# A change to a kernel

A Trainium2 kernel in raw Bass. Each change is traced through the code before it is run; then its result is given, and at the end why.

## The inputs

From the reference program:

~~~python
D_MODEL = 1024
BATCH = 1
SEQ = 128
DEPTH = 2
DEC_BATCH = 1
DEC_SEQ = 128
PAST_LEN = 128
GRID_W = 64
MA_HEADS = 4
MA_DK = 128
MA_DV = 128
MA_CHUNK = 64
NA_HEADS = 8
NA_DH = 64
NA_KR_MAX = 8
NA_KC = 16
NA_QB = 16
NA_KB = NA_QB + NA_KC
CTX_QBLOCK = 128
HG_HEADS = 4
HG_DK = 128
HG_DV = 128
HG_CHUNK = 32
BRANCH_W = 512
MA_W = MA_HEADS * MA_DK
NA_W = NA_HEADS * NA_DH
HG_W = HG_HEADS * HG_DK
N_GROUPS = 4
EXP_PER_GROUP = 4
N_EXPERTS = N_GROUPS * EXP_PER_GROUP
TOP_K_INNER = 2
D_EXPERT = 512
ROPE_BASE = 10000.0
LN_EPS = 1e-5
RMS_EPS = 1e-6
DEEPNORM_ALPHA = (2 * DEPTH) ** 0.25
DEEPNORM_BETA = (8 * DEPTH) ** -0.25
IN_SIZES = (MA_W, MA_W, MA_HEADS * MA_DV, MA_HEADS * MA_DV,
            MA_HEADS, MA_HEADS, MA_HEADS, MA_HEADS,
            NA_W, NA_W, NA_W,
            HG_W, HG_W, HG_W, HG_HEADS * HG_DV, HG_HEADS * HG_DV,
            D_MODEL, D_MODEL, D_MODEL)
N_IN = sum(IN_SIZES)
kernel_name = "hybrid_mlstm_natten_hgrn2_hmoe_diffusion_step"
~~~

The reference program's inputs, by name, type and shape:

~~~text
x_prompt: float32 [1, 128, 1024]
x_sample: float32 [1, 128, 1024]
c: float32 [1, 1024]
cache_na_k: float32 [1, 2, 8, 128, 64]
cache_na_v: float32 [1, 2, 8, 128, 64]
state_mlstm_C: float32 [1, 2, 2, 4, 128, 128]
state_mlstm_n: float32 [1, 2, 2, 4, 128]
state_mlstm_m: float32 [1, 2, 2, 4]
state_hgrn: float32 [1, 2, 2, 4, 128, 128]
c_ctx: float32 [1024]
w_mod: float32 [2, 1024, 6144]
b_mod: float32 [2, 6144]
w_in: float32 [2, 1024, 9232]
b_in: float32 [2, 9232]
mlstm_fbias: float32 [2, 2, 4]
hgrn_lb_logits: float32 [2, 2, 512]
na_rpb: float32 [2, 8, 15, 31]
w_branch: float32 [2, 3, 512, 1024]
w_out: float32 [2, 1024, 1024]
ln_g: float32 [2, 2, 1024]
ln_b: float32 [2, 2, 1024]
w_rg: float32 [2, 1024, 4]
w_re: float32 [2, 1024, 16]
w_e1: float32 [2, 16, 1024, 512]
w_e3: float32 [2, 16, 1024, 512]
w_e2: float32 [2, 16, 512, 1024]
~~~

## The kernel

This version passes the check below. Parts that the changes do not touch are left out, as marked.

~~~python
from contextlib import ExitStack
import numpy as np
import concourse.bass as bass
from concourse import mybir
F32 = mybir.dt.float32
U8 = mybir.dt.uint8
I32 = mybir.dt.int32
ALU = mybir.AluOpType
ACT = mybir.ActivationFunctionType
X = mybir.AxisListType.X
P = 128
D = 1024
DEPTH = 2
G = 2
KT = D // P
W = 512
HEADS = 4
DK = 128
NAH, NAD = 8, 64
BT = W // P
NE = 16
FE = 512
GRID_W = 64
NEG = -1.0e30
TINY, LN_MAX = 1.0e-19, 1.0e19
LN_EPS, RMS_EPS = 1e-5, 1e-6
ALPHA = (2 * DEPTH) ** 0.25
QSCALE = DK ** -0.5
NSCALE = NAD ** -0.5
RING = 3
SLOT = KT * W
N_MOD, N_IN, N_BR, N_OUT = 12, 18, 3, 2
MOD_SLOT = list(range(N_MOD))
IN_SLOT = [N_MOD + c for c in range(N_IN)]
FIRST_EXPERT_SLOT = N_MOD + N_IN + N_BR + N_OUT
SLOTS = FIRST_EXPERT_SLOT + 3 * NE
CAP = P // 2
PASSES = G * P // CAP
STEPS = PASSES * NE
assert N_IN % RING == 0
CF_F, CF_B, CQ, CI, AQ, AK, AV, AO, BQ, BK, BV, CG = range(12)
CHUNK_COL = [3600, 4112, 4624, 5136, 0, 512, 1024, 1536, 2064, 2576, 3088, 5648] + [6160 + W * j for j in range(6)]
GATES_COL = 2048
GATE_BUF = [CF_F, CF_B, CQ, CI, AQ, AK]
LEVELS = [64, 32, 16, 8, 4, 2, 1]
NL = len(LEVELS)
EARLY_MOD = [[0, 2], [1, 3]]
MODS_AFTER = [dict(zip([2, 3, 5, 6, 7, 9, 10, 11, 13, 14, 15, 16], [(0, m) for m in range(4, N_MOD)] + [(1, m) for m in range(4)])),
              dict(zip([2, 4, 6, 8, 10, 12, 14, 16], [(1, m) for m in range(4, N_MOD)]))]
MOD_ADDS = [(0, m) for m in EARLY_MOD] + [(l, [m]) for after in MODS_AFTER for l, m in after.values()]
MROWS = 32
ZC = 2 * (N_MOD - 1)
SHIFT, SCALE, GATE = (0, 3), (1, 4), (2, 5)
def mod_row(vec, half_, g):
    return 2 * (2 * vec + half_) + g
def ring_order(l):
    order = []
    for c in range(N_IN):
        order.append(("in", l, c))
        if c in MODS_AFTER[l]:
            order.append(("mod",) + MODS_AFTER[l][c])
    order += [("branch", l, b) for b in range(N_BR)] + [("out", l, hf) for hf in range(N_OUT)]
    return [("none", l, i) for i in range(-len(order) % RING)] + order
RING_ORDER = [ring_order(l) for l in range(DEPTH)]
AT = [{item: i for i, item in enumerate(order)} for order in RING_ORDER]
FIRST_EXPERT = [len(order) for order in RING_ORDER]
BASE = [sum(n + PASSES * 3 * NE for n in FIRST_EXPERT[:l]) for l in range(DEPTH)]
AHEAD = 2
RING_BASE = [BASE[l] - AHEAD * l for l in range(DEPTH)]
EMPTY = [sum(item[0] == "none" for item in order) for order in RING_ORDER]
def stream_slot(kind, l, i):
    at = {"mod": MOD_SLOT, "in": IN_SLOT}.get(kind, list(range(N_MOD + N_IN + (N_BR if kind == "out" else 0), SLOTS)))
    return l * SLOTS + at[i]
def fields(sizes):
    at, out = 0, {}
    for name, n in sizes:
        out[name] = (at, n)
        at += n
    return out, at
CONST, N_CONST = fields([("ident", P), ("fold", MROWS), ("tri_f", P), ("tri_b", P), ("rest_f", P), ("rest_b", P),
# ... lines 81 to 83 left out
CONST_EARLY, CONST_USED = CONST["tri_f"][0], CONST["level_f"][0]
LDATA, N_LDATA = fields([("C0", 2 * W), ("S0", 2 * W), ("rpb", 2 * W), ("ck", W), ("cv", W), ("w_gates", KT * MROWS),
                         ("w_route", KT * MROWS), ("b_gates", 16), ("fbias", 8), ("n0", 8), ("m0", 16),
                         ("past", DEPTH), ("b_rows", W)])
BIG_LDATA = LDATA["b_rows"][0]
H_ROUNDS = []
# ... lines 90 to 93 left out
T_ROUNDS = [("gates", 0, 0), ("forget", 0, 0), ("cumsum", 0, 0)]
# ... lines 95 to 97 left out
    T_ROUNDS += [("gate", _g, 0)]
for _g in range(G):
    T_ROUNDS += [("na_turn", _g, 0)] + [("na_cache", _g, 0)] * (_g == 1)
    for _p in range(2):
        T_ROUNDS += [("na_scores", _g, _p), ("na_probs", _g, _p), ("na_out", _g, _p)]
NH, NT = len(H_ROUNDS), len(T_ROUNDS)
QUARTERS = 4 * N_IN
def ready_quarter(chunk, g):
    return 4 * chunk + 2 * g + 2
SPARE = {"prep": 2, "silu": 1, "state": 1, "norm_state": 2, "cumsum": 1, "max": 1, ("gate", 0): 1, ("decay", 1): 1, "na_scores": 1}
ROTATE_AT = 24
def plan(rounds, first, needs):
    at, q = [], first
    for r in rounds:
        q = max([q] + [ready_quarter(c, g) for c, g in needs(r)])
        at.append(q)
        q += 1 + SPARE.get(r[:2], SPARE.get(r[0], 0))
    return at
def h_needs(r):
    kind, g, _ = r
    return {"prep": [(CQ, g)], "out": [(CI, g)], "gate": [(CG, g)]}.get(kind, [])
def t_needs(r):
    kind, g, _ = r
    return {"turn": [(AK, g)], "read_f": [(AV, g)], "gate": [(AO, g)], "na_turn": [(BK, g)], "na_out": [(BV, g)]}.get(kind, [])
TURN_AT = QUARTERS - 4
LB_AT = 8
H_AT = plan(H_ROUNDS, 0, h_needs)
T_AT = plan(T_ROUNDS, 6, t_needs)
assert max(H_AT + T_AT) < TURN_AT and T_AT[0] <= LB_AT and ROTATE_AT >= ready_quarter(AK, 1) and LB_AT + 4 < H_AT[H_ROUNDS.index(("silu", 0, 0))]
assert all(ready_quarter(12 + j, 0) - 1 > (H_AT[-3] if j < 4 else T_AT[T_ROUNDS.index(("gate", 1, 0))]) for j in range(6))
def build(nc, dram, out):
    ctx = ExitStack()
    with ctx:
        def sb(name, shape, dt=F32):
            return ctx.enter_context(nc.sbuf_tensor(name, shape, dt))
        def sem(name):
            return ctx.enter_context(nc.semaphore(name))
# ... lines 135 to 148 left out
        row_mem = nc.dram_tensor("row_mem", (DEPTH, MROWS * W), F32, kind="Internal").ap()
# ... lines 150 to 154 left out
        K_F, Q_B, Q_F, K_B = range(4)
# ... lines 156 to 168 left out
        gate_b = [hbuf[:, 8 * W:12 * W].rearrange("p (a n) -> p a n", a=2 * G), spare]
        lnt = hbuf[:, 12 * W:13 * W]
# ... lines 171 to 194 left out
        sent = tbuf[:, 6 * W + 32:6 * W + 32 + G * NE].rearrange("p (g n) -> p g n", g=G)
        most = tbuf[:, 6 * W + 80:6 * W + 81]
# ... lines 197 to 200 left out
        def small(*shape):
            n = int(np.prod(shape))
            a = small_at[0]
            small_at[0] += n
            v = sm[:, a:a + n]
            if len(shape) == 2:
                v = v.rearrange("p (a b) -> p a b", a=shape[0])
            if len(shape) == 3:
                v = v.rearrange("p (a b c) -> p a b c", a=shape[0], b=shape[1])
            return v
# ... lines 211 to 228 left out
        bn6 = small(G, 2, 6)
# ... lines 230 to 238 left out
        psum = ctx.enter_context(nc.psum_tensor("psum", [P, 8, W], F32))
        PJ, EX, PP, T = 0, 2, 4, 6
        BRANCH = [AO, BQ, CG]
        TURNED = [T, PP, T]
        BR_BANK = [2, 0]
        Y_MOE = [(2, 3), (6, 7)]
        UP, XG, OUT = (0, 1), 4, 5
        MODS = 5
        def bank(b, n=1):
            return psum[:, b, :] if n == 1 else psum[:, b:b + n, :]
        def heads(ap):
            return ap.rearrange("p (h n) -> p h n", h=HEADS)
        def crossing(first, second, half, cols):
            base, step = qk[:, first, cols], (second - first) * W + half
            return bass.AP(base.tensor, base.offset, [base.ap[0], [2 * half, base.ap[1][1] // (2 * half)], [step, 2], [1, half]])
        def totals(half):
            if half == 1:
                return f_T
            at = 9 * W + 2 * (W - 2 * W // half)
            return hbuf[:, at:at + 2 * W // half].rearrange("p (d n) -> p d n", d=2)
        def widen(engine, arrays, half, side):
            v = qk[:, arrays, :].rearrange("p d (m s n) -> p d m s n", s=2, n=half)[:, :, :, side, :]
            other = totals(half).rearrange("p d (m s) -> p d m s", s=2)[:, :, :, 1 - side]
            return engine.tensor_tensor(v, v, other.unsqueeze(3).to_broadcast([P, 2, W // (2 * half), half]), ALU.mult)
        def over_heads(ap):
            return ap.unsqueeze(1).to_broadcast([P, HEADS, P])
        def over_cols(ap, n=P):
            return ap.unsqueeze(2).to_broadcast([P, 4, n])
        def c_(name):
            a, n = CONST[name]
            return const[:, a:a + n]
        def l_(name):
            a, n = LDATA[name]
            return ldata[:, a:a + n]
        ident = c_("ident")
        ones = c_("ones").to_broadcast([P, P])
        level_mask = c_("level_mask").bitcast(U8).rearrange("p (i n) -> p i n", i=NL)
        tri = [c_("tri_f"), c_("tri_b")]
        rest = [c_("rest_f"), c_("rest_b")]
# ... lines 278 to 298 left out
        slot_used = sem("slot_used")
        ln_loaded = sem("ln_loaded")
# ... lines 301 to 335 left out
        out_filled = sem("out_filled")
        ln_var = sem("ln_var")
        ln_rstd = sem("ln_rstd")
        rt_filled = sem("rt_filled")
        rt_half = sem("rt_half")
        rt_exp = sem("rt_exp")
        h2_turned = sem("h2_turned")
        h2_ready = sem("h2_ready")
        sent_ready = sem("sent_ready")
        ranked = sem("ranked")
        fullest_ready = sem("fullest_ready")
        rank_moved = sem("rank_moved")
        pick_ready = sem("pick_ready")
        gathered = sem("gathered")
        xg_ready = sem("xg_ready")
        up_exp = sem("up_exp")
        hid_ready = sem("hid_ready")
        hid_turned = sem("hid_turned")
        hidT_ready = sem("hidT_ready")
# ... lines 355 to 358 left out
        spread = sem("spread")
        dve_chain, pool_chain, act_chain = sem("dve_chain"), sem("pool_chain"), sem("act_chain")
        moe_chain = sem("moe_chain")
        dve_tick, pool_tick, act_tick, pe_tick, sp_tick = (sem(f"{n}_tick") for n in ("dve", "pool", "act", "pe", "sp"))
# ... lines 363 to 367 left out
        N_STATE = 4 * 16
        class Chain:
            def __init__(self, eng, s, per, index=0):
                self.eng, self.s, self.per, self.index, self.n = eng, s, per, index, 0
            def __call__(self, ins, alone=None):
                self.n += 1
                ins.then_inc(self.s, 1)
                self.eng.wait_ge(self.s, self.index * self.per + self.n)
                if alone is not None:
                    self.eng.sem_inc(alone, 1)
            def close(self):
                assert self.n <= self.per, (self.s, self.n)
                if self.n < self.per:
                    self.eng.sem_inc(self.s, self.per - self.n)
        def proj(l, c, g):
            return l * (2 * N_IN) + (2 * RING + 2 * c + g + 1)
        def added(l, m):
            return MOD_ADDS.index((l, [m])) + 1
        def all_added(l):
            return 2 + sum(len(after) for after in MODS_AFTER[:l + 1])
        def used(l, i):
            return BASE[l] + (RING + i + 1)
        def used_e(l, p, e, j):
            return p * (3 * NE) + e * 3 + (BASE[l] + RING + FIRST_EXPERT[l] + j + 1)
        def ring_e(l, j):
            return (RING_BASE[l] + FIRST_EXPERT[l] - AHEAD + j) % RING
        def arrived_e(l, p, e, j):
            return p * (NE * 16) + e * 16 + ((RING_BASE[l] + FIRST_EXPERT[l] - AHEAD + j) // RING + 1) * 16
        def step(l, p, e):
            return l * STEPS + p * NE + (e + 1)
        def credit(eng, counts):
            for s, per in counts:
                eng.sem_inc(s, per)
        PE_STEP = ((gathered, 1), (sel_turned, 1), (hid_turned, 1), (spread, 4))
        ACT_STEP = ((up_exp, 1), (selT_ready, 1), (hidT_ready, 1), (eout_ready, 1))
        DVE_STEP = ((pick_ready, 1), (sel_ready, 1), (xg_ready, 1), (hid_ready, 1), (moe_chain, 3))
        def skip(eng, l, counts):
            for s, per in counts:
                eng.wait_ge(s, (l * PASSES + 1) * (NE * per) + per)
                eng.sem_inc(s, (PASSES - 1) * NE * per)
        def fullest_expert(eng, l):
            eng.wait_ge(fullest_ready, l + 1)
            eng.sem_inc(ticks[eng], 1)
            return eng.value_load(fullest[0:1, 0:1], min_val=0, max_val=G * P)
        def further_passes(eng, n, one_pass, otherwise):
            with eng.If(n > CAP):
                with eng.Fori(1, PASSES) as p:
                    one_pass(p)
            with eng.Else():
                otherwise()
        def arrived(l, i):
            return ((RING_BASE[l] + i) // RING + 1) * 16
        N_HALF = {"forget": 2, "decay": 1, "gate": 1, "na_scores": 1}
        half_before = [sum(N_HALF.get(r[0], 0) for r in T_ROUNDS[:n]) for n in range(NT)]
        halves = sum(N_HALF.get(r[0], 0) for r in T_ROUNDS)
        def half(l, n, i=0):
            return l * halves + (half_before[n] + i + 1)
        def in_order(h_round, t_round, q):
            for n in range(NH):
                if H_AT[n] == q:
                    h_round(n)
            for n in range(NT):
                if T_AT[n] == q:
                    t_round(n)
        T_CHUNK = {(kind, g): c for g in range(G) for kind, c in (("turn", AK), ("read_f", AV), ("na_turn", BK), ("na_out", BV))}
        block = ctx.enter_context(nc.Block())
        @block.sync
        def _(sp):
            def load(l, i):
                kind, item_l, n = RING_ORDER[l][i]
                j = (RING_BASE[l] + i) % RING
                sp.wait_ge(slot_used, BASE[l] + (i + 1))
                if kind == "none":
                    sp.sem_inc(slot_loaded[j], 16)
                else:
                    sp.dma_start(ring[:, j, :], dram["stream"][stream_slot(kind, item_l, n)]).then_inc(slot_loaded[j], 16)
            def load_early(i):
                m = (EARLY_MOD[0] + EARLY_MOD[1])[i]
                sp.dma_start(early_slot[i], dram["stream"][stream_slot("mod", 0, m)]).then_inc(early_loaded[i], 16)
            def norm_and_gates(l, sub):
                r = mod_row(GATE[sub], 0, 0)
                sp.dma_start(lnb[sub], dram["ln"][l * 2 + sub]).then_inc(ln_loaded, 16)
                sp.wait_ge(rows_stored, l * 16 + 16)
                sp.dma_start(gate_b[sub].rearrange("p a n -> p (a n)"),
                             row_mem[l, r * W:(r + 2 * G) * W].unsqueeze(0).to_broadcast([P, 2 * G * W])).then_inc(ln_loaded, 16)
            def layer_data(l):
                sp.dma_start(ldata[:, :BIG_LDATA], dram["ldata"][l, :, :BIG_LDATA]).then_inc(ldata_loaded, 16)
            def bounds_data():
                sp.dma_start(lb_e, dram["lb_logits"]).then_inc(lb_loaded, 16)
# ... lines 457 to 464 left out
            for l in range(DEPTH):
# ... lines 466 to 494 left out
                def expert_slot(p, e, j, free):
                    r = ring_e(l, j)
                    sp.wait_ge(slot_used, used_e(l, p, e, free))
                    sp.dma_start(ring[:, r, :], dram["stream"][e * 3 + (l * SLOTS + FIRST_EXPERT_SLOT + j)]).then_inc(slot_loaded[r], 16)
                def first_pass():
                    expert_slot(0, 0, 2, 2 - RING - AHEAD)
                    expert_slot(0, 1, 0, 0 - RING - AHEAD)
                    expert_slot(0, 1, 1, 1 - RING - AHEAD)
                    expert_slot(0, 1, 2, 2 - RING)
                    with sp.Fori(2, NE) as e:
                        for j in range(3):
                            expert_slot(0, e, j, j - RING)
                def expert_pass(p):
                    with sp.Fori(0, NE) as e:
                        for j in range(3):
                            expert_slot(p, e, j, j - RING)
                def no_pass():
                    for j in range(3):
                        sp.wait_ge(slot_loaded[ring_e(l, j)], arrived_e(l, 1, -1, j))
                        sp.sem_inc(slot_loaded[ring_e(l, j)], (PASSES - 1) * 16 * NE)
# ... lines 515 to 524 left out
        def _(pe):
# ... lines 526 to 528 left out
            def slot(l, *item):
                i = AT[l][item]
                j = (RING_BASE[l] + i) % RING
                pe.wait_ge(slot_loaded[j], arrived(l, i))
                return ring[:, j, :].rearrange("p (k n) -> p k n", k=KT)
            def turn(b, src):
                for j in range(4):
                    mm = pe.transpose(psum[:, b, j * P:(j + 1) * P], src[:, j * P:(j + 1) * P], ident)
                return mm
            def turn_x(l, sub, g, at):
                pe.wait_ge(x_ready, l * 4 + (2 * sub + g + 1))
                for b in range(2):
                    turn(at + b, x[:, g, b * W:(b + 1) * W]).then_inc(xt_filled, 1)
            def x_turned(l, sub, g):
                pe.wait_ge(xt_read, l * 4 + (2 * sub + g + 1))
                pe.wait_ge(xt_read_act, l * 4 + (2 * sub + g + 1))
            def mod_products(w, m, b, start, stop):
                for k in range(KT):
                    j = k % 4
                    mm = pe.matmul(psum[MROWS * j:MROWS * (j + 1), b, :], scZ[:, k, ZC - 2 * m:ZC - 2 * m + MROWS], w[:, k, :],
                                   start=(start and k < 4), stop=(stop and k >= 4))
                return mm
            def early_mod(part):
                for i in range(2):
                    n = 2 * part + i
                    pe.wait_ge(early_loaded[n], 16)
                    mm = mod_products(early_slot[n].rearrange("p (k n) -> p k n", k=KT), EARLY_MOD[part][i], T, i == 0, i == 1)
                mm.then_inc(early_filled, 1)
                pe.wait_ge(ident_loaded, 16)
                pe.wait_ge(rows_added, part + 1)
                mod_columns([0], T + 1).then_inc(cols_filled, 1)
            def narrow(w, b):
                for k in range(KT):
                    j = k % 4
                    mm = pe.matmul(psum[MROWS * j:MROWS * (j + 1), b, 0:G * P], w[:, k, :], hT[:, k, :], start=(k < 4), stop=(k >= 4))
                return mm
            def narrow_tokens(n, b, at):
                for g in range(G):
                    mm = pe.matmul(psum[:, b, at + g * n:at + (g + 1) * n], parts[:, g * P:(g + 1) * P], fold[:, 0:n], start=True, stop=True)
                return mm
            def mod_columns(layers, b):
                for l in layers:
                    for j in range(4):
                        at = 4 * (l - layers[0]) + j
                        mm = pe.matmul(psum[:, b, at * MROWS:(at + 1) * MROWS], rows[:, l, j * P:(j + 1) * P], fold,
                                       start=True, stop=True)
                return mm
            for l in range(DEPTH):
# ... lines 577 to 693 left out
                def turn_branch(b):
                    for g in range(G):
                        for k in range(BT):
                            mm = pe.transpose(psum[:, TURNED[b] + k // 2, (k % 2) * 256 + g * P:(k % 2) * 256 + (g + 1) * P],
                                              ch[:, g, BRANCH[b], k * P:(k + 1) * P], ident)
                    mm.then_inc(br_turned, 1)
                def hold_clock(n):
                    for _ in range(n):
                        pe.matmul(bank(5), ident, const[:, 0:W], start=True, stop=True)
# ... lines 703 to 716 left out
                for q in ([0, 2, 1, 3] if l == 0 else [0, 1, 2, 3]) + list(range(4, QUARTERS)):
# ... lines 718 to 737 left out
                    if part:
                        mm.then_inc(slot_used if g else proj_filled, 1)
                    if q % 4 == 3 and c in MODS_AFTER[l]:
                        lm, m = MODS_AFTER[l][c]
                        w = slot(l, "mod", lm, m)
                        pe.wait_ge(rows_added, added(lm, m) - 1)
                        mod_products(w, m, MODS, True, True).then_inc(slot_used, 1)
                pe.wait_ge(br_ready, l * 3 + 1)
                turn_branch(2)
                for b in range(N_BR):
# ... lines 748 to 752 left out
                    for g in range(G):
                        if (b, g) == (0, 1):
                            pe.wait_ge(proj_read, proj(l, N_IN - 1, 1))
                        for hf in range(2):
                            if b:
                                pe.wait_ge(br_added, l * 12 + (4 * (b - 1) + 2 * g + hf + 1))
                            for k in range(BT):
                                mm = pe.matmul(bank(BR_BANK[g] + hf), brT[:, b % 2, k, g * P:(g + 1) * P],
                                               w[:, k, hf * W:(hf + 1) * W], start=(k == 0), stop=(k == BT - 1))
                            mm.then_inc(slot_used if (g, hf) == (1, 1) else br_filled, 1)
                for g in range(G):
                    for b in range(2):
# ... lines 765 to 767 left out
                def out_proj(g, hf):
                    w = slot(l, "out", l, hf)
                    for k in range(KT):
                        mm = pe.matmul(bank(2 * hf + g), hT[:, k, g * P:(g + 1) * P], w[:, k, :],
                                       start=(k == 0), stop=(k == KT - 1))
                    mm.then_inc(slot_used if g else out_filled, 1)
                def route(g):
                    for k in range(KT):
                        mm = pe.matmul(psum[:, 4, 20 * g:20 * g + 20], hT[:, k, g * P:(g + 1) * P], w_route[:, k, 0:20],
                                       start=(k == 0), stop=(k == KT - 1))
                    mm.then_inc(rt_filled, 1)
                def tokens_back(g):
                    for b in range(2):
                        for j in range(4):
                            mm = pe.transpose(psum[:, 2 * b + g, j * P:(j + 1) * P], hT[:, 4 * b + j, g * P:(g + 1) * P], ident)
                        mm.then_inc(h2_turned, 1)
# ... lines 784 to 792 left out
                turn_x(l, 1, 1, 6)
                hold_clock(2)
                x_turned(l, 1, 1)
                route(1)
                tokens_back(1)
                hold_clock(5)
                pe.wait_ge(sent_ready, l + 1)
                pe.matmul(psum[:, T, 0:NE], rest[1], sent[:, 0, :], start=True, stop=True)
                pe.matmul(psum[:, T, NE:2 * NE], ones, sent[:, 0, :], start=True, stop=False)
                pe.matmul(psum[:, T, NE:2 * NE], rest[1], sent[:, 1, :], start=False, stop=True)
                pe.matmul(psum[:, T, 2 * NE:3 * NE], ones, sent[:, 0, :], start=True, stop=False)
                pe.matmul(psum[:, T, 2 * NE:3 * NE], ones, sent[:, 1, :], start=False, stop=True).then_inc(ranked, 1)
                pe.wait_ge(h2_ready, l * 4 + 4)
                w_down = ring[:, ring_e(l, 2), :].rearrange("p (k n) -> p k n", k=BT)
                halves_of = [slice(0, CAP), slice(CAP, P)]
                def gather(n, part, at):
                    pe.wait_ge(pick_ready, n + 2)
                    pe.wait_ge(xg_ready, n + part if at == XG else n)
                    for j in range(4):
                        for g in range(G):
                            mm = pe.matmul(psum[:, at, j * P:(j + 1) * P], h2tok[:, g, (4 * part + j) * P:(4 * part + j + 1) * P],
                                           e_pick[:, g, :], start=(g == 0), stop=(g == G - 1))
                    mm.then_inc(gathered, 1)
                def up(j, p, e, i, ahead=False, rest=None):
                    if ahead:
                        pe.wait_ge(ahead_loaded[j], l * 16 + 16)
# ... lines 819 to 822 left out
                    for k in range(KT):
                        if rest is not None and k == KT // 2:
                            pe.wait_ge(xg_ready, rest)
                        for hf in range(2):
                            mm = pe.matmul(psum[halves_of[hf], UP[j], 0:FE // 2], xgT[:, k, halves_of[i]], w_up[:, k, hf * (FE // 2):(hf + 1) * (FE // 2)],
                                           start=(k == 0), stop=(k == KT - 1))
                    mm.then_inc(slot_used, 1)
                def spread_group(n, i, g, opens=False, closes=False):
                    for hf in range(2):
                        pe.matmul(bank(Y_MOE[g][hf]), e_selT[i][halves_of[hf], g, :], e_out[halves_of[hf], :], start=opens, stop=closes)\
                          .then_inc(spread, 1)
                def pair(p, e, first=False, last=False):
                    for i in range(2):
                        n = step(l, p, e + i)
# ... lines 837 to 858 left out
                        for k in range(BT):
                            for hf in range(2):
                                mm = pe.matmul(psum[halves_of[hf], OUT, :], ehidT[:, (k % 2) * P + (k // 2) * CAP:(k % 2) * P + (k // 2) * CAP + CAP],
                                               w_down[:, k, hf * W:(hf + 1) * W], start=(k == 0), stop=(k == BT - 1))
                        mm.then_inc(slot_used, 1)
                        if i == 0:
                            up(0, p, e, 1)
# ... lines 866 to 872 left out
                def expert_pass(p):
                    n = step(l, p, 0)
                    pe.wait_ge(eout_ready, n)
                    gather(n, 0, XG)
                    gather(n, 1, OUT)
                    pe.wait_ge(xg_ready, n + 1)
                    up(0, p, 0, 0, ahead=isinstance(p, int), rest=n + 2)
                    pair(p, 0, first=True)
                    with pe.Fori(2, NE - 3, 2) as e:
                        pair(p, e)
                    n_fullest = fullest_expert(pe, l) if isinstance(p, int) else None
                    pair(p, NE - 2, last=True)
                    return n_fullest
                def no_pass():
                    pe.wait_ge(slot_used, used_e(l, 1, 0, -1))
                    pe.sem_inc(slot_used, (PASSES - 1) * 3 * NE)
                    skip(pe, l, PE_STEP)
                further_passes(pe, expert_pass(0), expert_pass, no_pass)
                if l + 1 < DEPTH:
                    hold_clock(6)
        @block.scalar
        def _(act):
            credit(act, ACT_STEP)
            act.preload_act_table_set("natural_log_exp_and_others")
            act.wait_ge(c_loaded, 16)
            act.activation(mod_scratch, scT[:, :, :], ACT.Exp, scale=-1.0).then_inc(exp_c, 1)
            def modulate(l, sub, g, at, both=1):
                act.wait_ge(mod_ready, l + sub + 1)
                act.wait_ge(xt_filled, l * 8 + (4 * sub + 2 * g + 2))
                for j in range(4):
                    scale, shift = (mod[:, l, j, r:r + 1] for r in (mod_row(SCALE[sub], 1, g), mod_row(SHIFT[sub], 1, g)))
                    ins = act.activation(hT[:, 4 + j, g * P:(g + 1) * P], psum[:, at + 1, j * P:(j + 1) * P], ACT.Identity,
                                         scale=scale, bias=shift)
                ins.then_inc(xt_read_act, both)
            for l in range(DEPTH):
# ... lines 908 to 1003 left out
                def sum_rows():
                    act.wait_ge(rows_summed, l + 1)
                    link(act.activation(row_sum, psum[0:MROWS, EX, :], ACT.Copy), rows_copied)
                    act.dma_start(row_mem[l].rearrange("(r n) -> r n", r=MROWS), row_sum).then_inc(rows_stored, 16)
                def branch_out(b):
                    act.wait_ge(br_turned, l * 3 + (b + 1))
                    if b == 2:
                        act.wait_ge(slot_used, used(l, AT[l]["branch", l, 0]))
                    act.activation(tbuf[:, (b % 2) * 1024:(b % 2) * 1024 + 1024].rearrange("p (b n) -> p b n", b=2),
                                   bank(TURNED[b], 2), ACT.Copy).then_inc(br_ready, 1)
# ... lines 1014 to 1042 left out
                for g in range(G):
                    for b in range(2):
                        act.wait_ge(yt_filled, l * 4 + (2 * g + b + 1))
                        act.activation(hT[:, 4 * b:4 * b + 4, g * P:(g + 1) * P],
                                       bank(4 + 2 * g + b).rearrange("p (k n) -> p k n", k=4), ACT.Copy).then_inc(yt_ready, 1)
                def norm_scale(sub, g):
                    act.wait_ge(ln_var, l * 4 + (2 * sub + g + 1))
                    link(act.activation(rstd[:, g, :], rstd[:, g, :], ACT.Ln))
                    act.activation(rstd[:, g, :], rstd[:, g, :], ACT.Exp, scale=-0.5).then_inc(ln_rstd, 1)
                def tokens_back(g):
                    for b in range(2):
                        act.wait_ge(h2_turned, l * 4 + (2 * g + b + 1))
                        act.activation(h2tok[:, g, b * W:(b + 1) * W], bank(2 * b + g), ACT.Copy).then_inc(h2_ready, 1)
# ... lines 1056 to 1064 left out
                def sigmoid_exp(n, p, e):
                    act.wait_ge(slot_used, used_e(l, p, e, 0))
                    act.wait_ge(hid_ready, n)
                    act.activation(esig, psum[:, UP[0], 0:FE // 2], ACT.Exp, scale=-1.0).then_inc(up_exp, 1)
                def pair(p, e, first=False, last=False):
                    for i in range(2):
                        n = step(l, p, e + i)
                        act.wait_ge(sel_turned, n + 1)
                        if not (first and i == 0):
                            act.wait_ge(spread, (n - 1) * 4)
                        act.activation(e_selT[i].rearrange("p g n -> p (g n)"), psum[:, OUT, 0:G * P], ACT.Copy).then_inc(selT_ready, 1)
                        act.wait_ge(hid_turned, n + 1)
                        act.activation(ehidT, psum[:, UP[0], 0:FE // 2], ACT.Copy).then_inc(hidT_ready, 1)
                        act.wait_ge(slot_used, used_e(l, p, e + i, 2))
                        act.wait_ge(spread, n * 4)
                        act.activation(e_out, bank(OUT), ACT.Copy).then_inc(eout_ready, 1)
                        if not (last and i == 1):
                            sigmoid_exp(n + 1, p, e + i + 1)
                def expert_pass(p):
                    act.wait_ge(spread, step(l, p, 0) * 4)
                    sigmoid_exp(step(l, p, 0), p, 0)
                    pair(p, 0, first=True)
                    with act.Fori(2, NE - 3, 2) as e:
                        pair(p, e)
                    n_fullest = fullest_expert(act, l) if isinstance(p, int) else None
                    pair(p, NE - 2, last=True)
                    return n_fullest
                def no_pass():
                    skip(act, l, ACT_STEP)
# ... lines 1094 to 1100 left out
        def _(dve):
# ... lines 1102 to 1116 left out
            for l in range(DEPTH):
                link = Chain(dve, dve_chain, 300, l)
                def columns(b, layers, plus_one):
                    n = len(layers)
                    link(dve.tensor_copy(mod[:, layers[0]:layers[0] + n, :, :],
                                         psum[:, b, 0:4 * n * MROWS].rearrange("p (l j r) -> p l j r", l=n, j=4)))
                    for i, (lm, sub) in enumerate(plus_one):
                        r = mod_row(SCALE[sub], 0, 0)
                        ins = ts(mod[:, lm, :, r:r + 4], mod[:, lm, :, r:r + 4], 1.0, None, ALU.add)
                        if i < len(plus_one) - 1:
                            link(ins)
                    return ins
                def modulate(l, sub, g, at, b=0):
                    dve.wait_ge(xt_filled, l * 8 + (4 * sub + 2 * g + b + 1))
                    for j in range(4):
                        scale, shift = (mod[:, l, j, r:r + 1] for r in (mod_row(SCALE[sub], b, g), mod_row(SHIFT[sub], b, g)))
                        ins = ts(hT[:, 4 * b + j, g * P:(g + 1) * P], psum[:, at + b, j * P:(j + 1) * P], scale, shift, ALU.mult, ALU.add)
                    ins.then_inc(xt_first if b else xt_read, 1)
# ... lines 1135 to 1193 left out
                def t_round(n):
# ... lines 1195 to 1215 left out
                    elif kind == "max":
                        for d in range(2):
                            link(tt(heads(am), heads(bank(T + d)), over_heads(mask[d]), ALU.add))
                            link(dve.tensor_reduce(mx[:, d, g, :], heads(am), X, ALU.max))
                        tt(mx[:, :, g, :], mx[:, :, g, :], m0[:, :, g, :], ALU.max).then_inc(t_dve, 1)
                    elif kind == "decay":
                        for d in range(2):
# ... lines 1223 to 1302 left out
                for q in range(QUARTERS):
# ... lines 1304 to 1321 left out
                    if q % 2:
                        if g:
                            dve.wait_ge(slot_used, used(l, AT[l]["in", l, c]))
                        else:
                            dve.wait_ge(proj_filled, l * N_IN + (c + 1))
# ... lines 1327 to 1332 left out
                        if g and c in MODS_AFTER[l]:
                            lm, m = MODS_AFTER[l][c]
                            dve.wait_ge(slot_used, used(l, AT[l]["mod", lm, m]))
                            dve.wait_ge(rows_added, added(lm, m) - 1)
                            tt(rows[:, lm, :], rows[:, lm, :], bank(MODS), ALU.add).then_inc(rows_added, 1)
# ... lines 1338 to 1342 left out
                for b in range(3):
                    for g in range(G):
                        for hf in range(2):
                            n = 2 * g + hf
                            if n == 3:
                                dve.wait_ge(slot_used, used(l, AT[l]["branch", l, b]))
                            else:
                                dve.wait_ge(br_filled, l * 9 + (3 * b + n + 1))
                            gate = ch[:, g, GATE_BUF[2 * b + hf], :]
                            yh = y[:, g, hf * W:(hf + 1) * W]
                            if b == 0:
                                tt(yh, bank(BR_BANK[g] + hf), gate, ALU.mult).then_inc(br_added, 1)
                            else:
                                dve.wait_ge(br_added, l * 12 + (4 * b + n))
                                link(tt(lnt, bank(BR_BANK[g] + hf), gate, ALU.mult))
                                tt(yh, yh, lnt, ALU.add).then_inc(br_added, 1)
                def finish(sub, g):
                    dve.wait_ge(ln_loaded, l * 64 + (32 * sub + 32))
                    for hf in range(2):
                        if sub == 0:
                            if g:
                                dve.wait_ge(slot_used, used(l, AT[l]["out", l, hf]))
                            else:
                                dve.wait_ge(out_filled, l * 2 + (hf + 1))
                            src = bank(2 * hf + g)
                        else:
                            src = bank(Y_MOE[g][hf])
                        xh = x[:, g, hf * W:(hf + 1) * W]
                        link(tt(lnt, src, gate_b[sub][:, 2 * hf + g, :], ALU.mult))
                        if sub == 0:
                            link(stt(out=xh, in0=xh, scalar=ALPHA, in1=lnt, op0=ALU.mult, op1=ALU.add))
                        else:
                            link(tt(xh, xh, lnt, ALU.add))
                        link(dve.bn_stats(bn6[:, g, hf, :], xh), dve_tick)
                    link(dve.bn_aggr(bn2[:, g, :], bn6[:, g, :, :].rearrange("p a b -> p (a b)")))
                    ts(rstd[:, g, :], bn2[:, g, 1:2], LN_EPS, None, ALU.add).then_inc(ln_var, 1)
                    link(stt(out=x[:, g, :], in0=x[:, g, :], scalar=bn2[:, g, 0:1], in1=lnb[sub][:, 0, :], op0=ALU.subtract, op1=ALU.mult))
                    dve.wait_ge(ln_rstd, l * 4 + (2 * sub + g + 1))
                    stt(out=x[:, g, :], in0=x[:, g, :], scalar=rstd[:, g, :], in1=lnb[sub][:, 1, :], op0=ALU.mult, op1=ALU.add)\
                        .then_inc(x_ready, 1)
                finish(0, 0)
                modulate(l, 1, 0, 4)
                finish(0, 1)
                modulate(l, 1, 1, 6)
                dve.wait_ge(rt_filled, l * G + G)
                link(dve.tensor_copy(lg.rearrange("p g n -> p (g n)"), psum[:, 4, 0:G * 20]))
                def first_max(sel, val, mx_):
                    link(dve.tensor_reduce(mx_, val, X, ALU.max))
                    link(tt(sel, val, mx_.unsqueeze(2).to_broadcast([P, G, 4]), ALU.is_equal))
                    link(tt(sel, sel, c_("first").unsqueeze(1).to_broadcast([P, G, 4]), ALU.mult))
                    link(dve.tensor_reduce(r_pre, sel, X, ALU.max))
                    link(tt(sel, sel, r_pre.unsqueeze(2).to_broadcast([P, G, 4]), ALU.is_equal))
# ... lines 1395 to 1398 left out
                first_max(r_o1, r_le, r_m1)
                link(stt(out=r_le, in0=r_o1, scalar=NEG, in1=r_le, op0=ALU.mult, op1=ALU.add))
                first_max(r_o2, r_le, r_m2)
                link(tt(r_in, r_o1, r_o2, ALU.add))
                tt(sent.rearrange("p g (a b) -> p g a b", a=4), r_sel.unsqueeze(3).to_broadcast([P, G, 4, 4]),
                   r_in.unsqueeze(2).to_broadcast([P, G, 4, 4]), ALU.mult).then_inc(sent_ready, 1)
                tt(r_e, r_m2, r_m1, ALU.subtract).then_inc(rt_half, 1)
                dve.wait_ge(sent_ready, l + 1)
                dve.wait_ge(ranked, l + 1)
                sums = psum[:, T, 0:3 * NE].rearrange("p (a n) -> p a n", a=3)
                link(stt(out=rank, in0=sums[:, 0:G, :], scalar=1.0, in1=sent, op0=ALU.add, op1=ALU.mult))
                def weights():
                    dve.wait_ge(rt_exp, l * 2 + 1)
                    link(dve.tensor_reduce(r_p, r_d, X, ALU.add))
                    link(dve.reciprocal(r_p, r_p))
                    dve.wait_ge(rt_exp, l * 2 + 2)
                    link(ts(r_w, r_e, 1.0, None, ALU.add))
                    link(dve.reciprocal(r_w, r_w))
                    link(tt(r_w, r_w, r_p, ALU.mult))
                    link(tt(r_e, r_e, r_w, ALU.mult))
                    link(tt(r_o1, r_o1, r_w.unsqueeze(2).to_broadcast([P, G, 4]), ALU.mult))
                    link(tt(r_o2, r_o2, r_e.unsqueeze(2).to_broadcast([P, G, 4]), ALU.mult))
                    link(tt(r_in, r_o1, r_o2, ALU.add))
                    link(tt(gw.rearrange("p g (a b) -> p g a b", a=4), r_sel.unsqueeze(3).to_broadcast([P, G, 4, 4]),
                            r_in.unsqueeze(2).to_broadcast([P, G, 4, 4]), ALU.mult))
                    dve.sem_inc(ldata_free, 1)
                    link(dve.tensor_reduce(most, sums[:, G, :], X, ALU.max))
                    ts(fullest[:, :], most, 0.0, None, ALU.add).then_inc(fullest_ready, 1)
                def pick_pair(n, e):
                    dve.wait_ge(gathered, n)
                    for i in range(2):
                        for g in range(G):
                            ins = ts(e_pick[:, g, i * CAP:(i + 1) * CAP], c_("iota"), rank[:, g, bass.ds(e + i, 1)], None, ALU.is_equal)
                        ins.then_inc(pick_ready, 1)
                def select(n, e):
                    dve.wait_ge(sel_turned, n)
                    for g in range(G):
                        ins = ts(e_sel[:, g, :].rearrange("p (a n) -> p a n", a=2), c_("iota").unsqueeze(1).to_broadcast([P, 2, CAP]),
                                 rank[:, g, bass.ds(e, 1)], gw[:, g, bass.ds(e, 1)], ALU.is_equal, ALU.mult)
                    ins.then_inc(sel_ready, 1)
                def tokens_in(n, part, at):
                    dve.wait_ge(gathered, n + 1)
                    dve.tensor_copy(xgT[:, 4 * part:4 * part + 4, :], bank(at).rearrange("p (k s) -> p k s", k=4)).then_inc(xg_ready, 1)
                def silu(n):
                    mlink = Chain(dve, moe_chain, 3, n)
                    dve.wait_ge(up_exp, n + 1)
                    mlink(ts(esig, esig, 1.0, None, ALU.add))
                    mlink(dve.reciprocal(esig, esig))
                    mlink(tt(esig, esig, psum[:, UP[0], 0:FE // 2], ALU.mult))
                def pair(p, e, first=False, last=False):
                    for i in range(2):
                        n = step(l, p, e + i)
                        dve.wait_ge(slot_used, used_e(l, p, e + i, 1))
                        dve.wait_ge(hid_turned, n)
                        tt(ehid, esig, psum[:, UP[1], 0:FE // 2], ALU.mult).then_inc(hid_ready, 1)
# ... lines 1454 to 1466 left out
                def expert_pass(p):
                    n = step(l, p, 0)
                    pick_pair(n, 0)
                    tokens_in(n, 0, XG)
                    tokens_in(n + 1, 1, OUT)
                    if isinstance(p, int):
                        weights()
                    select(n, 0)
                    silu(n)
                    pair(p, 0, first=True)
                    dve.sem_inc(dve_tick, 1)
                    with dve.Fori(2, NE - 3, 2) as e:
                        pair(p, e)
                    n_fullest = fullest_expert(dve, l) if isinstance(p, int) else None
                    pair(p, NE - 2, last=True)
                    return n_fullest
                def next_pass(p):
                    dve.wait_ge(ln_loaded, l * 64 + 64)
                    dve.wait_ge(spread, step(l, p, 0) * 4)
                    parts = [(g, slice(hf * W, (hf + 1) * W), bank(Y_MOE[g][hf])) for g in range(G) for hf in range(2)]
                    for i, (g, cols, src) in enumerate(parts):
                        tt(y_part[:, g, cols], src, gate_b[1][:, 2 * (i % 2) + g, :], ALU.mult)
                    ts(rank, rank, -float(CAP), None, ALU.add).then_inc(rank_moved, 1)
                    dve.wait_ge(rank_moved, l * (PASSES - 1) + p)
                    for g, cols, _ in parts:
                        tt(x[:, g, cols], x[:, g, cols], y_part[:, g, cols], ALU.add)
                    expert_pass(p)
                    dve.wait_ge(spread, step(l, p, NE) * 4)
                    dve.sem_inc(dve_tick, 1)
                def no_pass():
                    dve.sem_inc(rank_moved, PASSES - 1)
                    skip(dve, l, DVE_STEP)
                    dve.wait_ge(spread, (l * PASSES + 1) * (NE * 4) + 4)
                further_passes(dve, expert_pass(0), next_pass, no_pass)
                for g in range(G):
                    finish(1, g)
                    if l + 1 < DEPTH:
                        modulate(l + 1, 0, g, 2 + 2 * g)
                dve.wait_ge(x_ready, l * 4 + 6)
                link.close()
        @block.gpsimd
        def _(pool):
            tt = pool.tensor_tensor
            pool.wait_ge(const_loaded, 16)
            for l in range(DEPTH):
                link = Chain(pool, pool_chain, 64, l)
                pool.wait_ge(ldata_loaded, l * 16 + 16)
# ... lines 1514 to 1531 left out
                def diagonal(v, g):
                    for d in range(2):
                        ins = tt(heads(dg[:, d, :]), over_heads(ident), over_cols(v[:, d, g, :]), ALU.mult)
                    return ins
# ... lines 1536 to 1584 left out
    def put(name, v):
        a, n = CONST[name]
        c[:, a:a + n] = np.asarray(v, np.float32).reshape(P, n)
# ... lines 1588 to 1621 left out
def bias_index():
    t = np.arange(P)
    r, c = t // GRID_W, t % GRID_W
    start = np.clip(c - 8, 0, GRID_W - 16)
    inside = (c[None, :] >= start[:, None]) & (c[None, :] < start[:, None] + 16)
    dr = r[None, :] - r[:, None] + 7
    dc = np.clip(c[None, :] - c[:, None] + 15, 0, 30)
    return np.where(inside, dr * 31 + dc, -1)
def kernel(**inputs):
# ... lines 1631 to 1633 left out
    def tiles(w, k):
        return w.reshape(k, P, -1).transpose(1, 0, 2).reshape(P, -1)
    def padded(w):
        return np.concatenate([w, np.zeros((D, MROWS - w.shape[1]), np.float32)], 1)
    def rep(a):
        return np.broadcast_to(a.reshape(1, -1), (P, a.size))
# ... lines 1640 to 1659 left out
        def put(name, a):
            at, n = LDATA[name]
            ldata[l, :a.shape[0], at:at + n] = a.reshape(a.shape[0], n)
# ... lines 1663 to 1702 left out
    dram = {k[3:]: nc.dram_tensor(k, a.shape, mybir.dt.from_np(a.dtype), kind="ExternalInput").ap() for k, a in arrays.items()}
    out = {k: nc.dram_tensor(f"out_{k}", s, F32, kind="ExternalOutput").ap() for k, s in outs.items()}
# ... lines 1705 to 1710 left out
~~~

## The check

Each version is built for the chip and then run in the instruction-level simulator with its race detector on. The run must end, and the outputs must be finite and agree with the reference within bounds. A version can fail by a data race, a semaphore race, a deadlock, NaN or inf, wrong values, a read of memory that it has not written, or a refusal by the build. The simulator fills memory that was never written with NaN and refuses most reads of bytes that still belong to an earlier tile. The race detector takes semaphore waits and drains, with what follows from them, as order. Queue order serves between TensorE's matmuls and transposes, except in the row-tile case below; on another engine it does not order a compute instruction's write after an earlier compute instruction's read, whatever the distance. It also counts as data races, when nothing orders them, two engines on one PSUM bank and 32-partition quadrant, reads included; two matmuls from different row tiles of one tiling mode into one bank and quadrant; and two Pool instructions in which different Q7 cores both read or both write the same 16 partitions, the cores being counted from each operand's start partition. A wait on an engine's compute instruction covers its earlier compute instructions. Most reads of SBUF or PSUM bytes last written under another tensor's name are refused, padding included.

## Change 1, to the kernel above

~~~diff
--- before.py
+++ after.py
@@ -104,7 +104,7 @@
 QUARTERS = 4 * N_IN
 def ready_quarter(chunk, g):
     return 4 * chunk + 2 * g + 2
-SPARE = {"prep": 2, "silu": 1, "state": 1, "norm_state": 2, "cumsum": 1, "max": 1, ("gate", 0): 1, ("decay", 1): 1, "na_scores": 1}
+SPARE = {"prep": 2, "silu": 1, "state": 1, "norm_state": 2, "cumsum": 1, "max": 1, ("gate", 0): 1, ("decay", 1): 1, "na_scores": 1, ("na_turn", 1): 1, ("na_probs", 1): 1}
 ROTATE_AT = 24
 def plan(rounds, first, needs):
     at, q = [], first
@@ -342,7 +342,7 @@
         h2_turned = sem("h2_turned")
         h2_ready = sem("h2_ready")
         sent_ready = sem("sent_ready")
-        ranked = sem("ranked")
+        ranked, totalled = sem("ranked"), sem("totalled")
         fullest_ready = sem("fullest_ready")
         rank_moved = sem("rank_moved")
         pick_ready = sem("pick_ready")
@@ -799,9 +799,9 @@
                 pe.wait_ge(sent_ready, l + 1)
                 pe.matmul(psum[:, T, 0:NE], rest[1], sent[:, 0, :], start=True, stop=True)
                 pe.matmul(psum[:, T, NE:2 * NE], ones, sent[:, 0, :], start=True, stop=False)
-                pe.matmul(psum[:, T, NE:2 * NE], rest[1], sent[:, 1, :], start=False, stop=True)
-                pe.matmul(psum[:, T, 2 * NE:3 * NE], ones, sent[:, 0, :], start=True, stop=False)
-                pe.matmul(psum[:, T, 2 * NE:3 * NE], ones, sent[:, 1, :], start=False, stop=True).then_inc(ranked, 1)
+                pe.matmul(psum[:, T, NE:2 * NE], rest[1], sent[:, 1, :], start=False, stop=True).then_inc(ranked, 1)
+                pe.matmul(psum[:, T + 1, 0:NE], ones, sent[:, 0, :], start=True, stop=False)
+                pe.matmul(psum[:, T + 1, 0:NE], ones, sent[:, 1, :], start=False, stop=True).then_inc(totalled, 1)
                 pe.wait_ge(h2_ready, l * 4 + 4)
                 w_down = ring[:, ring_e(l, 2), :].rearrange("p (k n) -> p k n", k=BT)
                 halves_of = [slice(0, CAP), slice(CAP, P)]
@@ -889,7 +889,7 @@
                     skip(pe, l, PE_STEP)
                 further_passes(pe, expert_pass(0), expert_pass, no_pass)
                 if l + 1 < DEPTH:
-                    hold_clock(6)
+                    hold_clock(3)
         @block.scalar
         def _(act):
             credit(act, ACT_STEP)
@@ -1356,30 +1356,35 @@
                                 dve.wait_ge(br_added, l * 12 + (4 * b + n))
                                 link(tt(lnt, bank(BR_BANK[g] + hf), gate, ALU.mult))
                                 tt(yh, yh, lnt, ALU.add).then_inc(br_added, 1)
-                def finish(sub, g):
-                    dve.wait_ge(ln_loaded, l * 64 + (32 * sub + 32))
-                    for hf in range(2):
-                        if sub == 0:
-                            if g:
-                                dve.wait_ge(slot_used, used(l, AT[l]["out", l, hf]))
-                            else:
-                                dve.wait_ge(out_filled, l * 2 + (hf + 1))
-                            src = bank(2 * hf + g)
+                def residual(sub, g, hf):
+                    if sub == 0:
+                        if g:
+                            dve.wait_ge(slot_used, used(l, AT[l]["out", l, hf]))
                         else:
-                            src = bank(Y_MOE[g][hf])
-                        xh = x[:, g, hf * W:(hf + 1) * W]
-                        link(tt(lnt, src, gate_b[sub][:, 2 * hf + g, :], ALU.mult))
-                        if sub == 0:
-                            link(stt(out=xh, in0=xh, scalar=ALPHA, in1=lnt, op0=ALU.mult, op1=ALU.add))
-                        else:
-                            link(tt(xh, xh, lnt, ALU.add))
-                        link(dve.bn_stats(bn6[:, g, hf, :], xh), dve_tick)
+                            dve.wait_ge(out_filled, l * 2 + (hf + 1))
+                        src = bank(2 * hf + g)
+                    else:
+                        dve.wait_ge(spread, (l * PASSES + 1) * (NE * 4) + (2 * g + hf + 1))
+                        src = bank(Y_MOE[g][hf])
+                    xh = x[:, g, hf * W:(hf + 1) * W]
+                    link(tt(lnt, src, gate_b[sub][:, 2 * hf + g, :], ALU.mult))
+                    if sub == 0:
+                        link(stt(out=xh, in0=xh, scalar=ALPHA, in1=lnt, op0=ALU.mult, op1=ALU.add))
+                    else:
+                        link(tt(xh, xh, lnt, ALU.add))
+                    link(dve.bn_stats(bn6[:, g, hf, :], xh), dve_tick)
+                def normalise(sub, g):
                     link(dve.bn_aggr(bn2[:, g, :], bn6[:, g, :, :].rearrange("p a b -> p (a b)")))
                     ts(rstd[:, g, :], bn2[:, g, 1:2], LN_EPS, None, ALU.add).then_inc(ln_var, 1)
                     link(stt(out=x[:, g, :], in0=x[:, g, :], scalar=bn2[:, g, 0:1], in1=lnb[sub][:, 0, :], op0=ALU.subtract, op1=ALU.mult))
                     dve.wait_ge(ln_rstd, l * 4 + (2 * sub + g + 1))
                     stt(out=x[:, g, :], in0=x[:, g, :], scalar=rstd[:, g, :], in1=lnb[sub][:, 1, :], op0=ALU.mult, op1=ALU.add)\
                         .then_inc(x_ready, 1)
+                def finish(sub, g):
+                    dve.wait_ge(ln_loaded, l * 64 + (32 * sub + 32))
+                    for hf in range(2):
+                        residual(sub, g, hf)
+                    normalise(sub, g)
                 finish(0, 0)
                 modulate(l, 1, 0, 4)
                 finish(0, 1)
@@ -1405,7 +1410,7 @@
                 tt(r_e, r_m2, r_m1, ALU.subtract).then_inc(rt_half, 1)
                 dve.wait_ge(sent_ready, l + 1)
                 dve.wait_ge(ranked, l + 1)
-                sums = psum[:, T, 0:3 * NE].rearrange("p (a n) -> p a n", a=3)
+                sums = psum[:, T, 0:G * NE].rearrange("p (a n) -> p a n", a=G)
                 link(stt(out=rank, in0=sums[:, 0:G, :], scalar=1.0, in1=sent, op0=ALU.add, op1=ALU.mult))
                 def weights():
                     dve.wait_ge(rt_exp, l * 2 + 1)
@@ -1422,7 +1427,8 @@
                     link(tt(gw.rearrange("p g (a b) -> p g a b", a=4), r_sel.unsqueeze(3).to_broadcast([P, G, 4, 4]),
                             r_in.unsqueeze(2).to_broadcast([P, G, 4, 4]), ALU.mult))
                     dve.sem_inc(ldata_free, 1)
-                    link(dve.tensor_reduce(most, sums[:, G, :], X, ALU.max))
+                    dve.wait_ge(totalled, l + 1)
+                    link(dve.tensor_reduce(most, psum[:, T + 1, 0:NE], X, ALU.max))
                     ts(fullest[:, :], most, 0.0, None, ALU.add).then_inc(fullest_ready, 1)
                 def pick_pair(n, e):
                     dve.wait_ge(gathered, n)
@@ -1496,12 +1502,15 @@
                 def no_pass():
                     dve.sem_inc(rank_moved, PASSES - 1)
                     skip(dve, l, DVE_STEP)
-                    dve.wait_ge(spread, (l * PASSES + 1) * (NE * 4) + 4)
                 further_passes(dve, expert_pass(0), next_pass, no_pass)
-                for g in range(G):
-                    finish(1, g)
-                    if l + 1 < DEPTH:
-                        modulate(l + 1, 0, g, 2 + 2 * g)
+                finish(1, 0)
+                residual(1, 1, 0)
+                if l + 1 < DEPTH:
+                    modulate(l + 1, 0, 0, 2)
+                residual(1, 1, 1)
+                normalise(1, 1)
+                if l + 1 < DEPTH:
+                    modulate(l + 1, 0, 1, 4)
                 dve.wait_ge(x_ready, l * 4 + 6)
                 link.close()
         @block.gpsimd
~~~

### Trace

1. Hunks in order.
 - `SPARE` gains `("na_turn", 1): 1` and `("na_probs", 1): 1`, moving entries of `T_AT`.
 - A new semaphore `totalled`.
 - PE: the two per-expert total matmuls move from bank T=6, columns 32:48, to bank T+1=7, columns 0:16. `ranked` is raised one group earlier and `totalled` after the totals.
 - `hold_clock(6)` becomes `hold_clock(3)`; these are matmuls to bank 5.
 - DVE: `finish` is split into `residual` and `normalise`. For sub 1 there are new waits on `spread`.
 - DVE: `sums` is narrowed to 2*NE columns; `most` reads bank 7 after waiting on `totalled`.
 - DVE: the `spread` wait in `no_pass` goes, and `residual(1, 1, 0)` moves ahead of `modulate(l + 1, 0, 0, 2)`.

2. The plan: does any assert break? `r[:2]` gives ("na_turn", 1), so only g=1 is stretched.
 - `na_turn` for g=0 needs BK=9, so its quarter s is at least 4*9+2=38.
 - From s the rounds fall as follows: scores s+1, probs s+3, out s+4, scores s+5, probs s+7, out s+8, `na_turn` g=1 s+9, cache s+11, scores s+12, probs s+14, out s+16, scores s+17, probs s+19, out s+21. Before the change the last was s+18.
 - With s=38 the BV needs are met: 42 for g=0 at s+4, and 44 for g=1.
 - The last quarter is then 59, below `TURN_AT`=68. The limit is s ≤ 46.
 - The round list before `gate` is left out, so s is not fixed by the printed lines. The gate for g=1 needs AO, which is 4*7+2+2=32. The last assert concerns `gate` and `H_AT`, both planned before the altered rounds.

3. Do shifted quarters break cross-engine order? `in_order` walks the same `H_AT` and `T_AT`, and `half` counts by round number, not by quarter, so its counts stay equal. The bodies of `h_round` and `t_round` are left out. The chunks written late go to `GATE_BUF` (CF_F, CF_B, CQ, CI, AQ, AK), while the printed needs of the na rounds are BK and BV. Nothing printed collides.

4. Is bank 7 free when the totals are written? `turn_x(l, 1, 1, 6)` filled banks 6 and 7. `x_turned(l, 1, 1)` waits for `xt_read` and `xt_read_act` at l*4+4, and ACT's `modulate` raises the latter after its reads of bank at+1=7. So ACT is finished with bank 7 before the totals. `route(1)` uses bank 4, `tokens_back(1)` uses banks 1 and 3, and `hold_clock` uses bank 5.

5. Accumulation in the two banks. In bank 6 the first group is a single matmul, and the second starts after it is finished. In bank 7, `start=True` on `ones`·`sent[:, 0]` opens and the second matmul adds. The Trainium skill (PSUM) says a first matmul clears bits over the whole bank and not data; no other group is open in bank 7. All operands span 128 rows, so no two row tiles meet. DVE may read bank 6 while PE writes bank 7; different banks do not collide.

6. Who may overwrite the totals before DVE reads them? Bank 7 is `Y_MOE[1][1]`, written next by `spread_group` of step 1. That product reads `e_selT`, which ACT copies after `sel_turned`. The turned data is `e_sel`, made by `select(n, 0)`. DVE calls `weights()` before `select`, and the reduce is a `link`, which waits for its own completion. The PE wait inside `pair` is left out, but the data it must wait for lies after the read. `dve.wait_ge(totalled, l + 1)` precedes the reduce, and PE raises it once per layer, before its `h2_ready` wait. Counts 1 and 2 for the two layers match; no cycle.

7. New operands: `psum[:, T + 1, 0:NE]` is [128,16] fp32, a single PSUM input, as `sums[:, G, :]` was. `rank` uses `sums[:, 0:G, :]` with a=2 over 32 columns, all written by PE before `ranked`. Both are legal and written.

8. The `spread` thresholds. PASSES = 256//64 = 4. ACT waits `step(l, 0, 0) * 4` = 4 before anything in layer 0, so 4 is credited at the start. Each step adds 2 groups × 2 halves = 4.
 - After step 1 the count is 8, after step 8 it is 36, after step 15 it is 64, and after step 16 it is 68.
 - For l=0 the four waits are 65, 66, 67, 68, for banks 2, 3, 6, 7. The first increment of the last step is g=0 hf=0 if g ascends. `spread_group` itself fixes hf ascending; the loop over g is in the left-out lines.
 - For l=1 the base is 5*64=320: layer 0 ends at 4+256=260, 15 steps give 320, and the waits are 321 to 324.

9. Can another increment meet these waits early? PE's `skip` adds 192 only after its own wait for (l*4+1)*64+4, that is 68 or 324, so every matmul increment has landed. On the other branch DVE has already waited `step(l, 3, NE) * 4`: 65*4=260 for layer 0, above 68. Both branches reach a complete sum.

10. What did the removed wait also cover? DVE now reads bank 2 at 65 while PE may still write bank 3, 6 or 7. These are separate banks, so that part is clear. DVE also writes `lnt` (hbuf 12W:13W), x and `bn6` while PE reads `e_selT` and `e_out`. Whether those share `lnt`'s bytes is in left-out lines; the printed aliases show none.

11. `residual(1, 1, 0)` moved forward. It writes `lnt` after the earlier linked use, and x[:, 1, 0:W], whose last PE reader, `turn_x(l, 1, 1)`, was drained through `xt_filled`. Its wait on `ln_loaded` was met inside `finish(1, 0)`. `modulate` then touches bank 2, hT and `mod` only. `residual(1, 1, 1)` still follows that `modulate`, so bank 7 is read no later in the sequence than before.

12. Banks of the next layer. `turn_x` for g=0 writes banks 2 and 3 after x_ready = (l+1)*4+1, which `normalise(1, 0)` raises after both g=0 residuals. Group 1 goes to banks 4 and 5 after x_ready l*4+6. `hold_clock` in bank 5 is earlier PE work, and the last spread needs `e_out`, which ACT has copied out of bank 5 by then. Fewer clock-holders remove no increments.

13. Deadlock and chain counts. DVE waits `spread`, then `ln_rstd` for g=0, then `xt_filled`, then `ln_rstd` for g=1: the same order of signals as before. Each residual has three links and `normalise` two, so the `dve_chain` total and the `dve_tick` count are unchanged, within 300.

14. Weighing: no certain fault appears. What stays open is the group order of the last spread, the start s, and aliasing of `lnt`. The riskiest new access is the read of bank 2 at `spread` 65, closed by `dve.wait_ge(spread, (l * PASSES + 1) * (NE * 4) + (2 * g + hf + 1))` matched with the hf loop of `spread_group`. The forecast is a pass.

Verdict before the run: it passes the check (chance of passing: 83 in 100).

### Result

The version passed the check. It also gave the right result on a Trainium2 chip.

## Why change 1 passed

A near version failed with a data race:

~~~text
PsumBankConflict: PSUM bank conflict (core 0): DVE READ(psum) and the earlier PE WRITE(psum) both use PSUM bank 6, partitions 0-31, and nothing orders them: the earlier instruction is PE instruction #926 and engine DVE is only synchronized with PE instructions through #924.
Prior Instruction I-1870 :  PE Matmult out=[dt.float32@psum_set+3104:[[4096, 128], [1, 16]]] in=[dt.float32@tbuf_set+3120:[[4096, 128], [1, 16]], dt.float32@const_set+1248:[[1477, 128], [0, 128]]] start_tensor_calc=False stop_tensor_calc=True tile_size=(128, 128) tile_position=(0, 0)  update:S[totalled]++1
[cut]
~~~

From that version to this one:

~~~diff
--- before.py
+++ after.py
@@ -801,6 +801,6 @@
                 pe.matmul(psum[:, T, NE:2 * NE], ones, sent[:, 0, :], start=True, stop=False)
                 pe.matmul(psum[:, T, NE:2 * NE], rest[1], sent[:, 1, :], start=False, stop=True).then_inc(ranked, 1)
-                pe.matmul(psum[:, T, 2 * NE:3 * NE], ones, sent[:, 0, :], start=True, stop=False)
-                pe.matmul(psum[:, T, 2 * NE:3 * NE], ones, sent[:, 1, :], start=False, stop=True).then_inc(totalled, 1)
+                pe.matmul(psum[:, T + 1, 0:NE], ones, sent[:, 0, :], start=True, stop=False)
+                pe.matmul(psum[:, T + 1, 0:NE], ones, sent[:, 1, :], start=False, stop=True).then_inc(totalled, 1)
                 pe.wait_ge(h2_ready, l * 4 + 4)
                 w_down = ring[:, ring_e(l, 2), :].rearrange("p (k n) -> p k n", k=BT)
@@ -1411,5 +1411,5 @@
                 dve.wait_ge(sent_ready, l + 1)
                 dve.wait_ge(ranked, l + 1)
-                sums = psum[:, T, 0:3 * NE].rearrange("p (a n) -> p a n", a=3)
+                sums = psum[:, T, 0:G * NE].rearrange("p (a n) -> p a n", a=G)
                 link(stt(out=rank, in0=sums[:, 0:G, :], scalar=1.0, in1=sent, op0=ALU.add, op1=ALU.mult))
                 def weights():
@@ -1429,5 +1429,5 @@
                     dve.sem_inc(ldata_free, 1)
                     dve.wait_ge(totalled, l + 1)
-                    link(dve.tensor_reduce(most, sums[:, G, :], X, ALU.max))
+                    link(dve.tensor_reduce(most, psum[:, T + 1, 0:NE], X, ALU.max))
                     ts(fullest[:, :], most, 0.0, None, ALU.add).then_inc(fullest_ready, 1)
                 def pick_pair(n, e):
~~~

The break was likeliest in raising `ranked` before the totals. DVE waits for `ranked`, then reads bank 6 in `link(stt(out=rank, in0=sums[:, 0:G, :], ...))`, while PE may still be doing the two total matmuls. The version holds because these write `psum[:, T + 1, 0:NE]`, bank 7, whose only reader from then until the first `spread_group` writes it follows `dve.wait_ge(totalled, l + 1)`.

The near version kept the totals in `psum[:, T, 2 * NE:3 * NE]`. Its message names that write: offset 3104 = 6 × 512 + 32 is bank 6, columns 32:48, by PE #926, which raises `totalled`; DVE was synchronized only through #924. The message does not name the DVE instruction. It is likely the `rank` read, since the `most` reduce comes after `totalled`. The columns are disjoint (0:32 against 32:48).

The deciding rule comes from the message and from the Trainium skill (PSUM), which agree: two engines on one bank and 32-partition quadrant need an order, whatever the columns. The original kernel raised `ranked` on the last total matmul, so that order covered both. Bank 7 was free because `x_turned(l, 1, 1)` waits for `xt_read_act` at l*4+4, raised after ACT read it.

The trace in hindsight. Step 5 decided it: "DVE may read bank 6 while PE writes bank 7; different banks do not collide", with step 4 (bank 7 free) and step 6 (read before overwrite). Step 14 ranked the bank 2 read at `spread` 65 as riskiest; the near version's run points to the `ranked` hand-over instead.

Step 13 is false in "the same order of signals as before": `spread` used to be awaited once, at 68 for layer 0, ahead of everything in `finish`; now 67 comes after the first `ln_rstd` and 68 after `xt_filled`. No cycle results. Step 8 is false in "before anything in layer 0": that `spread` wait opens ACT's `expert_pass`, after the layer's earlier work. The credit of 4 still follows, since the first `spread` products need what ACT copies after that wait.

The other counts recompute correctly. Steps 2, 3, 6, 8 and 10 leaned on left-out lines; the pass settles the start s, the group order and `lnt` aliasing for the simulator.

To carry over. When a PE completion signal is moved ahead of later matmuls, check whether those matmuls write the bank and quadrant that the released engine reads, even in other columns, and whether the bank they move to is free and read under its own wait.
